# Top-k threshold search split between VectorE and ScalarE, with re-signed Winograd projection units built on accumulating DMA

A Trainium2 kernel in Tile, reviewed for correctness before it was run.

## The reference

~~~python
import math
import jax, jax.numpy as jnp
from jax import lax
import numpy as np
D_MODEL = 2048
BATCH = 1
SEQ = 1024
DEPTH = 1
W_A = D_MODEL // 2
DH_A = 128
H_A = W_A // DH_A
D_C = D_MODEL // 8
H_IDX = 16
D_IDX = 64
TOPK_MAX = 256
Q_BLOCK = 128
W_M = D_MODEL - W_A
H_M = 4
DV_M = W_M // H_M
DK_M = DV_M // 2
CONV_W = 4
CHUNK = 64
N_BUCKETS = 32
MAX_DIST = 128
ALPHA = (2 * DEPTH) ** 0.25
BETA = (8 * DEPTH) ** -0.25
LN_EPS = 1e-5
SPLITS = (
    W_A,
    D_C,
    W_A,
    H_IDX * D_IDX,
    D_IDX,
    H_IDX,
    H_M * DK_M,
    H_M * DK_M,
    W_M,
    H_M,
    H_M,
    W_M,
    W_M,
)
N_COLS = sum(SPLITS)
kernel_name = 'hymba_dsa_mlstm_deepnorm'
def layer_norm(x, g, b):
    xf = x.astype(jnp.float32)
    mu = jnp.mean(xf, axis=-1, keepdims=True)
    var = jnp.mean(jnp.square(xf - mu), axis=-1, keepdims=True)
    return ((xf - mu) * lax.rsqrt(var + LN_EPS) * g + b).astype(x.dtype)
def rms_norm(x, g):
    xf = x.astype(jnp.float32)
    return (xf * lax.rsqrt(jnp.mean(xf * xf, axis=-1, keepdims=True) + LN_EPS) * g).astype(x.dtype)
def causal_dwconv(x, w, b):
    T = x.shape[1]
    xp = jnp.pad(x, ((0, 0), (CONV_W - 1, 0), (0, 0)))
    return sum(w[j] * xp[:, j:j + T] for j in range(CONV_W)) + b
def t5_bucket(rel):
    max_exact = N_BUCKETS // 2
    n = jnp.maximum(rel, 0)
    nf = jnp.maximum(n, 1).astype(jnp.float32)
    large = max_exact + (jnp.log(nf / max_exact) / math.log(MAX_DIST / max_exact)
                         * (N_BUCKETS - max_exact)).astype(jnp.int32)
    large = jnp.minimum(large, N_BUCKETS - 1)
    return jnp.where(n < max_exact, n, large)
def dsa_attention(q_lat, ckv, q_idx, k_idx, w_idx, rel_bias):
    B, T = ckv.shape[:2]
    n_sel = min(TOPK_MAX, T // 4)
    nb = T // Q_BLOCK
    key_pos = jnp.arange(T)
    def block(args):
        qb, qib, wb, start = args
        qpos = start + jnp.arange(Q_BLOCK)
        sc = jnp.einsum('bqhd,bsd->bqhs', qib, k_idx)
        score = jnp.einsum('bqh,bqhs->bqs', wb, jax.nn.relu(sc)).astype(jnp.float32)
        causal = key_pos[None, :] <= qpos[:, None]
        score = jnp.where(causal[None], score, -jnp.inf)
        _, sel = lax.top_k(score, n_sel)
        c_sel = jax.vmap(lambda c, i: c[i])(ckv, sel)
        logits = jnp.einsum('bqhc,bqkc->bhqk', qb, c_sel).astype(jnp.float32) * (DH_A ** -0.5)
        rel = qpos[None, :, None] - sel
        bias = rel_bias[t5_bucket(rel)]
        logits = logits + jnp.transpose(bias, (0, 3, 1, 2)).astype(jnp.float32)
        logits = jnp.where((rel >= 0)[:, None], logits, -jnp.inf)
        p = jax.nn.softmax(logits, axis=-1).astype(ckv.dtype)
        return jnp.einsum('bhqk,bqkc->bqhc', p, c_sel)
    def to_blocks(a):
        return jnp.moveaxis(a.reshape((B, nb, Q_BLOCK) + a.shape[2:]), 1, 0)
    out = lax.map(block, (to_blocks(q_lat), to_blocks(q_idx), to_blocks(w_idx),
                          jnp.arange(nb) * Q_BLOCK))
    return jnp.moveaxis(out, 0, 1).reshape(B, T, H_A, D_C)
def mlstm_chunkwise(q, k, v, i_pre, f_pre):
    B, T, H, DK = q.shape
    DV = v.shape[-1]
    nc = T // CHUNK
    f32 = jnp.float32
    def chunks(a):
        a = a.reshape((B, nc, CHUNK, H) + a.shape[3:])
        return jnp.moveaxis(jnp.moveaxis(a, 1, 0), 3, 2)
    qc = chunks(q.astype(f32))
    kc = chunks(k.astype(f32) * (DK ** -0.5))
    vc = chunks(v.astype(f32))
    ic = chunks(i_pre.astype(f32))
    lfc = chunks(jax.nn.log_sigmoid(f_pre.astype(f32)))
    tri = jnp.tril(jnp.ones((CHUNK, CHUNK), dtype=bool))
    def step(carry, xs):
        C, n, m = carry
        qq, kk, vv, ii, lf = xs
        b = jnp.cumsum(lf, axis=-1)
        logD = jnp.where(tri, b[..., :, None] - b[..., None, :] + ii[..., None, :], -jnp.inf)
        g = b + m[..., None]
        m_t = jnp.maximum(jnp.max(logD, axis=-1), g)
        S = jnp.einsum('bhld,bhsd->bhls', qq, kk) * jnp.exp(logD - m_t[..., None])
        inter = jnp.exp(g - m_t)
        num = jnp.einsum('bhls,bhsv->bhlv', S, vv) + inter[..., None] * jnp.einsum('bhld,bhvd->bhlv', qq, C)
        den = jnp.sum(S, axis=-1) + inter * jnp.einsum('bhld,bhd->bhl', qq, n)
        h = num / jnp.maximum(jnp.abs(den), jnp.exp(-m_t))[..., None]
        bL = b[..., -1]
        a = bL[..., None] - b + ii
        m_new = jnp.maximum(bL + m, jnp.max(a, axis=-1))
        decay = jnp.exp(bL + m - m_new)
        wgt = jnp.exp(a - m_new[..., None])
        C_new = decay[..., None, None] * C + jnp.einsum('bhl,bhlv,bhld->bhvd', wgt, vv, kk)
        n_new = decay[..., None] * n + jnp.einsum('bhl,bhld->bhd', wgt, kk)
        return (C_new, n_new, m_new), h
    init = (jnp.zeros((B, H, DV, DK), f32), jnp.zeros((B, H, DK), f32), jnp.zeros((B, H), f32))
    _, hs = lax.scan(step, init, (qc, kc, vc, ic, lfc))
    return jnp.transpose(hs, (1, 0, 3, 2, 4)).reshape(B, T, H, DV).astype(q.dtype)
def setup_inputs(seed: int = 0) -> dict:
    key = jax.random.key(seed)
    ks = jax.random.split(key, 20)
    f32 = jnp.float32
    nrm = lambda k, s, sc: jax.random.normal(k, s, f32) * sc
    return {
        'x': nrm(ks[0], (BATCH, SEQ, D_MODEL), 1.0),
        'w_in': nrm(ks[1], (DEPTH, D_MODEL, N_COLS), D_MODEL ** -0.5),
        'b_igate': nrm(ks[2], (DEPTH, H_M), 0.1),
        'b_fgate': jnp.linspace(3.0, 6.0, H_M, dtype=f32)[None] + nrm(ks[3], (DEPTH, H_M), 0.1),
        'kv_norm_g': 1.0 + nrm(ks[4], (DEPTH, D_C), 0.02),
        'w_uk': nrm(ks[5], (DEPTH, H_A, DH_A, D_C), D_C ** -0.5),
        'w_uv': nrm(ks[6], (DEPTH, H_A, D_C, DH_A), D_C ** -0.5),
        'idx_k_ln_g': 1.0 + nrm(ks[7], (DEPTH, D_IDX), 0.02),
        'idx_k_ln_b': nrm(ks[8], (DEPTH, D_IDX), 0.02),
        'rel_bias': nrm(ks[9], (N_BUCKETS, H_A), 0.5),
        'conv_w': nrm(ks[10], (DEPTH, CONV_W, 2 * H_M * DK_M), CONV_W ** -0.5),
        'conv_b': nrm(ks[11], (DEPTH, 2 * H_M * DK_M), 0.01),
        'mh_norm_g': 1.0 + nrm(ks[12], (DEPTH, W_M), 0.02),
        'w_out': nrm(ks[13], (DEPTH, W_A + W_M, D_MODEL), BETA * (W_A + W_M) ** -0.5),
        'ln_g': 1.0 + nrm(ks[14], (DEPTH, D_MODEL), 0.02),
        'ln_b': nrm(ks[15], (DEPTH, D_MODEL), 0.02),
    }
def reference(x, w_in, b_igate, b_fgate, kv_norm_g, w_uk, w_uv, idx_k_ln_g, idx_k_ln_b,
              rel_bias, conv_w, conv_b, mh_norm_g, w_out, ln_g, ln_b):
    B, T, _ = x.shape
    offs = [int(o) for o in np.cumsum(SPLITS)[:-1]]
    for l in range(DEPTH):
        proj = x @ w_in[l]
        (q_a, c_kv, z_a, q_i, k_i, w_i, q_m, k_m, v_m,
         i_m, f_m, o_m, z_m) = jnp.split(proj, offs, axis=-1)
        c_kv = rms_norm(c_kv, kv_norm_g[l])
        q_lat = jnp.einsum('bthd,hdc->bthc', q_a.reshape(B, T, H_A, DH_A), w_uk[l])
        q_i = q_i.reshape(B, T, H_IDX, D_IDX) * (D_IDX ** -0.5)
        k_i = layer_norm(k_i, idx_k_ln_g[l], idx_k_ln_b[l])
        w_i = w_i * (H_IDX ** -0.5)
        o_lat = dsa_attention(q_lat, c_kv, q_i, k_i, w_i, rel_bias)
        y_a = jnp.einsum('bthc,hcd->bthd', o_lat, w_uv[l]).reshape(B, T, W_A) * jax.nn.silu(z_a)
        qk = jax.nn.silu(causal_dwconv(jnp.concatenate([q_m, k_m], axis=-1), conv_w[l], conv_b[l]))
        q_m, k_m = jnp.split(qk, 2, axis=-1)
        h_m = mlstm_chunkwise(q_m.reshape(B, T, H_M, DK_M), k_m.reshape(B, T, H_M, DK_M),
                              v_m.reshape(B, T, H_M, DV_M), i_m + b_igate[l], f_m + b_fgate[l])
        hf = h_m.astype(jnp.float32)
        mu = jnp.mean(hf, axis=-1, keepdims=True)
        var = jnp.mean(jnp.square(hf - mu), axis=-1, keepdims=True)
        h_m = ((hf - mu) * lax.rsqrt(var + LN_EPS)).reshape(B, T, W_M) * mh_norm_g[l]
        y_m = h_m.astype(x.dtype) * jax.nn.sigmoid(o_m) * jax.nn.silu(z_m)
        y = jnp.concatenate([y_a, y_m], axis=-1) @ w_out[l]
        x = layer_norm(ALPHA * x + y, ln_g[l], ln_b[l])
    return x
_drawn_inputs = setup_inputs
def setup_inputs(seed=0):
    import zlib
    import numpy as np
    out = dict(_drawn_inputs(seed))
    spreads = {}
    factors = {'b_igate': 64.0,
     'kv_norm_g': 34.225,
     'idx_k_ln_g': 8.0,
     'idx_k_ln_b': 8.0,
     'rel_bias': 5.226,
     'conv_b': 8.0,
     'mh_norm_g': 147.903,
     'ln_g': 21.59,
     'ln_b': 21.318}
    for name, (base, spread) in spreads.items():
        noise = np.random.default_rng([zlib.crc32(name.encode()), seed]).standard_normal(out[name].shape)
        drawn = base * np.exp(spread * noise) if base else spread * noise
        out[name] = __import__('jax').numpy.asarray(drawn.astype(out[name].dtype))
    for name, factor in factors.items():
        out[name] = (out[name] * factor).astype(out[name].dtype)
    return out
~~~

## The kernel before

This version passed the check below.

Parts that the change does not touch are left out, as marked.

~~~python
import math
from contextlib import ExitStack
from types import SimpleNamespace
import numpy as np
import concourse.bass as bass
import concourse.tile as tile
from concourse import mybir
F32 = mybir.dt.float32
F32R = mybir.dt.float32r
BF16 = mybir.dt.bfloat16
I32 = mybir.dt.int32
AF = mybir.ActivationFunctionType
OP = mybir.AluOpType
PSUM = bass.MemoryType.PSUM
DRAM = bass.MemoryType.DRAM
P = 128
T = 1024
D = 2048
KT = D // P
H_A = 8
DH = 128
D_C = 256
H_IDX = 16
D_IDX = 64
TOPK = 256
H_M = 4
DV = 256
DK = 128
L = 128
NCH = T // L
N_BUCKETS = 32
MAX_DIST = 128
ALPHA = 2.0 ** 0.25
EPS = 1e-5
BIG = 1e30
O_QA, O_C, O_ZA, O_QI, O_KI, O_WI = 0, 1024, 1280, 2304, 3328, 3392
O_QM, O_KM, O_VM, O_I, O_F, O_OM, O_ZM = 3408, 3920, 4432, 5456, 5460, 5464, 6488
G_QI = 0
G_ZA = 8
G_QA = 16
G_HEAD = 24
NG = 48
M_C, M_KI, M_WI, M_IF, NM = 0, 256, 320, 336, 344
S_LNG, S_LNB, S_BI, S_BF, S_KVG, S_CONV, S_MHG = 0, 1, 2, 3, 4, 6, 46
NS = 54
W0 = 256
NV = 768
CK = 4
NU = 19
S4, WB, WR, TB = 11, 4, 6, 3
W_PRIO, A_PRIO, X_PRIO, I_PRIO, O_PRIO = 3000, 1500, 1500, 100, 200
K_LAG, K_D = 3, 3
C_0, C_D = 3, 3
AHEAD, LAG = 1, 2
def group_columns():
# ... lines 56 to 61 left out
    for h in range(H_M):
        g = G_HEAD + 6 * h
        for j in range(2):
            cols[g + 2 + 2 * j] = O_OM + h * DV + j * P + r
            cols[g + 3 + 2 * j] = O_ZM + h * DV + j * P + r
        cols[g] = O_QM + h * DK + r
        cols[g + 1] = O_KM + h * DK + r
# ... lines 69 to 81 left out
def kernel_body(ctx, tc, a, out):
    nc = tc.nc
    vec, act, pool, pe, sync = nc.vector, nc.scalar, nc.gpsimd, nc.tensor, nc.sync
    def split(hi, lo, src):
        act.copy(hi, src)
        vec.tensor_tensor(lo, src, hi.bitcast(F32), op=OP.subtract)
    def mm3(ps, ah, al, bh, bl, start, stop):
        pe.matmul(ps, ah, bh, start=start, stop=False)
        pe.matmul(ps, ah, bl, start=False, stop=False)
        return pe.matmul(ps, al, bh, start=False, stop=stop)
    def refine_rsqrt(y, var, t):
        vec.reciprocal(y, t)
# ... lines 94 to 97 left out
    cp = ctx.enter_context(tc.tile_pool(name="cp", bufs=1))
    dp = ctx.enter_context(tc.tile_pool(name="dp", bufs=1, space=DRAM))
    ident = cp.tile([P, P], F32, name="ident")
    pool.memset(ident, 0.0)
    pool.affine_select(out=ident, in_=ident, compare_op=OP.not_equal, fill=1.0, base=0,
                       pattern=[[-1, P]], channel_multiplier=1)
    smalls = cp.tile([P, NS], F32, name="smalls")
    eps = cp.tile([P, 1], F32, name="eps")
    vec.memset(eps, EPS)
    ones = cp.tile([P, P], F32, name="ones")
    vec.memset(ones, 1.0)
    def urgent():
        return tc.high_priority(offset=W_PRIO)
    one_col = cp.tile([P, 4, 2], F32, name="one_col")
    zero_col = cp.tile([P, 4, 2], F32, name="zero_col")
    vec.memset(zero_col, 0.0)
    vec.memset(one_col, 0.0)
    vec.memset(one_col[:, :, 0:1], 1.0)
    def small(j, p=P):
        return smalls[0:p, j:j + 1]
    gate_a = dp.tile([8, P, T], F32, name="gate_a")
    qa_d = dp.tile([8, P, T], F32, name="qa_d")
    c_d = dp.tile([2, P, T], F32, name="c_d")
    y_d = dp.tile([KT, P, T], F32, name="y_d")
    v_d = dp.tile([2, 2, P, 4, 512], F32, name="v_d")
    part_d = dp.tile([NU, P, 2, T], F32, name="part_d")
    if_d = dp.tile([2 * H_M, T], F32, name="if_d")
    rows_d = dp.tile([H_M, 2, T], F32, name="rows_d")
    decay_d = dp.tile([H_M, NCH], F32, name="decay_d")
    bias_d = dp.tile([H_A, NV], F32, name="bias_d")
    vec_d = dp.tile([P, H_A, NV], F32, name="vec_d")
    mask_d = [dp.tile([P, (t + 1) * P], BF16, name=f"mask_d{t}") for t in range(8)]
    def bcast_rows(ap):
        return bass.AP(tensor=ap.tensor, offset=ap.offset, ap=[[0, P]] + list(ap.ap))
    sp = ctx.enter_context(tc.tile_pool(name="sp", bufs=1))
    wp = ctx.enter_context(tc.tile_pool(name="wp", bufs=1))
    def s4(name, shape=(P, T), dt=F32):
        return sp.tile(list(shape), dt, name=name, tag="s4", bufs=S4)
    def load_w(src, prio):
        sh = list(src.shape)
        with tc.high_priority(offset=prio):
            raw = wp.tile(sh, F32, name="wraw", tag="wraw", bufs=WR)
            sync.dma_start(raw, src)
            wh = wp.tile(sh, F32R, name="wh", tag="wh", bufs=WB)
            wl = wp.tile(sh, F32R, name="wl", tag="wl", bufs=WB)
            split(wh, wl, raw)
        return wh, wl
    ph = ctx.enter_context(ExitStack())
    xp = ph.enter_context(tc.tile_pool(name="xp", bufs=1))
    ss = ctx.enter_context(tc.tile_pool(name="ss", bufs=4, space=PSUM))
    pp = ph.enter_context(tc.tile_pool(name="pp", bufs=4, space=PSUM))
    def x_tile(name, shape=(P, 4, 512), dt=F32R):
        return xp.tile(list(shape), dt, name=name, tag="xs", bufs=16)
# ... lines 151 to 155 left out
    def bank(name, shape=(P, 512)):
        return ss.tile(list(shape), F32, name=name, tag="b")
    def load_x(k):
        raw = s4("xraw")
        n = 2 if k == 0 else 1
        for i in range(n):
            s = slice(i * T // n, (i + 1) * T // n)
            sync.dma_start(raw[:, s], a["xT"][k][:, s])
        for i, s in enumerate(halves):
            split(xh(k, i), xl(k, i), raw[:, s])
    halves = [slice(0, 512), slice(512, 1024)]
    def project(ps, wh, wl, k):
        for i in range(2):
            pe.matmul(ps[i], wh, xh(k, i), start=k == 0, stop=False)
        for i in range(2):
            pe.matmul(ps[i], wh, xl(k, i), start=False, stop=False)
        for i in range(2):
            last_mm[0] = pe.matmul(ps[i], wl, xh(k, i), start=False, stop=k == KT - 1)
    last_mm, marks = [None], []
    def pj():
        return pp.tile([P, 512], F32, name="pj")
    def group(g):
        ps = [pj() for _ in halves]
        for k0 in range(0, KT, CK):
            wh, wl = load_w(a["wg"][g, :, k0:k0 + CK, :], W_PRIO)
            for k in range(CK):
                project(ps, wh[:, k], wl[:, k], k0 + k)
                marks.append(last_mm[0])
        return ps
    def group_tokens(hp, half, order):
        ps = [pj() for _ in range(4)]
        for n, k in enumerate(order):
            wh, wl = load_w(a["wv"][hp, :, k, :], W_PRIO)
            for t in range(4):
                ts = slice(t * P, (t + 1) * P)
# ... lines 191 to 193 left out
        for u in range(2):
# ... lines 195 to 198 left out
            sync.dma_start(v_d[hp, half, :, 2 * u:2 * u + 2, :], v)
    def gate_attention(j, ps, z=None):
        z = s4("z") if z is None else z
        with urgent():
# ... lines 203 to 206 left out
    def narrow(t, j0=0, j1=NM):
        return mi[t // 3][:, t % 3, j0:j1]
    def project_narrow(ps, t, wh, wl, k):
        ts = slice(t % 4 * P, (t % 4 + 1) * P)
        ps = ps[:, 0:NM]
# ... lines 212 to 268 left out
    st8 = cp.tile([P, 8, 6], F32, name="st8")
    mv8 = cp.tile([P, 8, 2], F32, name="mv8")
    rs8 = cp.tile([P, 8], F32, name="rs8")
    tt8 = cp.tile([P, 8], F32, name="tt8")
# ... lines 273 to 292 left out
    wi = cp.tile([P, 8, H_IDX], F32, name="wi")
    for t in range(8):
        act.mul(wi[:, t], narrow(t, M_WI, M_IF), (D_IDX * H_IDX) ** -0.5)
    ssq = cp.tile([P, 8], F32, name="ssq")
# ... lines 297 to 322 left out
    gcol = cp.tile([P, NCH, 3, H_M], F32, name="gcol")
    dec = cp.tile([P, H_M, NCH], F32, name="dec")
    def gates():
# ... lines 326 to 352 left out
        vec.scalar_tensor_tensor(out=u, in0=irow, scalar=small(S_BI, H_M), in1=b,
                                 op0=OP.add, op1=OP.subtract)
        vec.memset(keep, 0.0)
        vec.tensor_copy(ch(keep)[:, 1:, 0:1], ch(b)[:, :-1, L - 1:L])
        R = neg
        vec.tensor_tensor_scan(out=R, data0=keep, data1=u, initial=0.0, op0=OP.add, op1=OP.max)
        mp = cp.tile([H_M, NCH], F32, name="mp")
        rl = cp.tile([H_M, NCH], F32, name="rl")
        dc = cp.tile([H_M, NCH], F32, name="dc")
        vec.memset(mp, 0.0)
        vec.tensor_copy(rl, ch(R)[:, :, L - 1:L].rearrange("p c o -> p (c o)"))
        vec.tensor_tensor(mp[:, 1:], rl[:, :-1], ch(b)[:, :-1, L - 1:L].rearrange("p c o -> p (c o)"),
                          op=OP.add)
        vec.tensor_tensor(dc, mp, rl, op=OP.subtract)
        act.activation(dc, dc, AF.Exp)
        sync.dma_start(decay_d[:], dc)
        sync.dma_start(dec, bcast_rows(decay_d[:]))
        sync.dma_start(rows_d[:, 0], R)
        it = keep
        vec.tensor_tensor(ch(it), mp.unsqueeze(2).broadcast_to([H_M, NCH, L]), ch(R), op=OP.subtract)
        act.activation(it, it, AF.Exp)
        sync.dma_start(rows_d[:, 1], it)
        st = s4("st", (96, T))
        pool.memset(st, 0.0)
        vec.tensor_copy(st[0:H_M], u)
        wg = frow
        vec.tensor_tensor(ch(wg), ch(u), rl.unsqueeze(2).broadcast_to([H_M, NCH, L]), op=OP.subtract)
        act.activation(st[32:32 + H_M], wg, AF.Exp)
        vec.tensor_tensor(b, b, R, op=OP.add)
        act.activation(st[64:64 + H_M], b, AF.Exp, scale=-1.0)
        return st
    def gate_columns(st):
        for half in range(2):
# ... lines 386 to 389 left out
            vec.tensor_copy(gcol[:, half * 4:half * 4 + 4],
                            ps[:, 0:384].rearrange("p (c k h) -> p c k h", k=3, h=32)[:, :, :, 0:H_M])
    sc = {}
    pack = s4("sc24")
    sc[2], sc[4] = pack[:, 0:384], pack[:, 384:1024]
    for t in (3, 5, 6, 7):
        sc[t] = s4(f"sc{t}")[:, 0:(t + 1) * P]
    def index_head(h, q):
        for t in range(2, 8):
# ... lines 399 to 401 left out
            for i in range(n):
                s = slice(i * (w // n), (i + 1) * (w // n))
                ps = bank("sc")[:, 0:w // n]
                lq = q[:, t * P - W0:(t + 1) * P - W0]
                pe.matmul(ps, lq, khh[:, s], start=True, stop=False)
                pe.matmul(ps, lq, kll[:, s], start=False, stop=True)
                act.activation(r[:, s], ps, AF.Relu)
            wcol = wi[:, t, h:h + 1]
            if h == 0:
                vec.tensor_scalar(sc[t], r, wcol, 0.0, op0=OP.mult, op1=OP.add)
            else:
                vec.scalar_tensor_tensor(out=sc[t], in0=r, scalar=wcol, in1=sc[t],
                                         op0=OP.mult, op1=OP.add)
            if h == H_IDX - 1:
                d = sc[t][:, t * P:(t + 1) * P]
                pool.affine_select(out=d, in_=d, compare_op=OP.is_ge, fill=-3e38, base=0,
                                   pattern=[[-1, P]], channel_multiplier=1)
    cnt = cp.tile([P, 6], F32, name="cnt")
    sgn = cp.tile([P, 6], I32, name="sgn")
    sel = cp.tile([P, 6], I32, name="sel")
    cand = cp.tile([P, 6], I32, name="cand")
    take = cp.tile([P, 6], I32, name="take")
    thr = cp.tile([P, 6], F32, name="thr")
    def count(th, op):
        for t in range(2, 8):
            junk = s4("junk", (P, T), BF16)[:, 0:(t + 1) * P]
            vec.tensor_scalar(junk, sc[t], 0.0 if th is None else th[:, t - 2:t - 1], 0.0,
                              op0=op, op1=OP.add, accum_out=cnt[:, t - 2:t - 1])
    def search_sign():
        count(None, OP.is_ge)
        vec.tensor_scalar(sgn, cnt, TOPK - 0.5, -1.0, op0=OP.is_lt, op1=OP.mult)
        vec.memset(sel, 0)
    def search_bit(bit):
        vec.scalar_tensor_tensor(out=cand, in0=sel, scalar=1 << bit, in1=sgn,
                                 op0=OP.bitwise_or, op1=OP.bitwise_xor)
        count(cand.bitcast(F32), OP.is_ge)
        vec.tensor_scalar(take, cnt, TOPK - 0.5, float(1 << bit), op0=OP.is_ge, op1=OP.mult)
        vec.tensor_tensor(sel, sel, take, op=OP.bitwise_or)
    need = cp.tile([P, 6], F32, name="need")
    def search_rest():
        vec.tensor_tensor(thr.bitcast(I32), sel, sgn, op=OP.bitwise_xor)
        count(thr, OP.is_gt)
        vec.tensor_scalar(need, cnt, -1.0, float(TOPK), op0=OP.mult, op1=OP.add)
    def select(t):
        if True:
            w = (t + 1) * P
            col = slice(t - 2, t - 1)
            eq = s4("eq", (P, T), BF16)[:, 0:w]
            vec.tensor_scalar(eq, sc[t], thr[:, col], None, op0=OP.is_equal)
            pre = s4("pre")[:, 0:w]
            vec.tensor_tensor_scan(out=pre, data0=ones[:, 0:1].broadcast_to([P, w]), data1=eq, initial=0.0,
                                   op0=OP.mult, op1=OP.add)
            vec.scalar_tensor_tensor(out=pre, in0=pre, scalar=need[:, col], in1=eq,
                                     op0=OP.is_le, op1=OP.mult)
            vec.scalar_tensor_tensor(out=pre, in0=sc[t], scalar=thr[:, col], in1=pre,
                                     op0=OP.is_gt, op1=OP.max)
            m = s4("m", (P, T), BF16)[:, 0:w]
            vec.tensor_scalar(m, pre, -BIG, BIG, op0=OP.mult, op1=OP.add)
            sync.dma_start(mask_d[t][:], m)
    steps = [search_sign] + [(lambda b=b: search_bit(b)) for b in range(30, -1, -1)]
    steps += [search_rest] + [(lambda t=t: select(t)) for t in range(2, 8)]
    def search(n):
        for _ in range(n):
            if steps:
                steps.pop(0)()
    oh = s4("oh", (N_BUCKETS, NV))
    sync.dma_start(oh, a["onehot"])
    rb = cp.tile([N_BUCKETS, H_A], F32, name="rb")
    sync.dma_start(rb, a["rel_bias"])
    vb = s4("vb", (H_A, NV))
    for i in range(2):
        ps = bank("vb")[0:H_A, 0:NV // 2]
        s = slice(i * NV // 2, (i + 1) * NV // 2)
        pe.matmul(ps, rb, oh[:, s], start=True, stop=True)
        vec.tensor_copy(vb[:, s], ps)
    sync.dma_start(bias_d[:], vb)
# ... lines 478 to 480 left out
    for j in range(8):
# ... lines 482 to 484 left out
        else:
            group_tokens(0, 0, natural)
        with tc.high_priority(offset=I_PRIO), tc.issue_after(marks[n + 3].ins):
            for i in range(2):
                index_head(2 * j + i, q[i])
        if j < 7:
            q = index_queries(nxt)
    search(3)
    group_tokens(0, 1, natural)
    search(5)
    group_tokens(1, 0, late_first)
    search(5)
    def x_raw(k):
        raw = s4("xraw")
        sync.dma_start(raw, a["xT"][k])
        return raw
    X = {"a11": xb[0, 0], "a12": xb[1, 0], "a22": xb[1, 1]}
    top, bot = halves
    def x_sums(names):
        for n in names:
            X[n] = (x_tile("xh"), x_tile("xl"))
        for k in range(4):
            ra, rb = x_raw(k), x_raw(4 + k)
            u = s4("u", (P, 2, 512))
            if names[0] == "s1":
                pool.tensor_tensor(u[:, 0], ra[:, bot], rb[:, bot], op=OP.add)
                pool.tensor_tensor(u[:, 1], u[:, 0], ra[:, top], op=OP.subtract)
            else:
                pool.tensor_tensor(u[:, 1], ra[:, top], ra[:, bot], op=OP.subtract)
                pool.tensor_tensor(u[:, 0], rb[:, top], rb[:, bot], op=OP.subtract)
                pool.tensor_tensor(u[:, 0], u[:, 0], u[:, 1], op=OP.add)
            for i, n in enumerate(names):
                split(X[n][0][:, k], X[n][1][:, k], u[:, i])
    def x_forms_second():
        raws = [x_raw(8 + k) for k in range(8)]
        X = {}
        def form(name, srcs):
            X[name] = (x_tile("xh"), x_tile("xl"))
            for k in range(4):
                split(X[name][0][:, k], X[name][1][:, k], srcs[k])
        def sums(f0, f1, op, out=None):
            out = out or [t[:, i] for t in (s4("u", (P, 2, 512)), s4("u", (P, 2, 512))) for i in range(2)]
            for o, i0, i1 in zip(out, f0, f1):
                pool.tensor_tensor(o, i0, i1, op=op)
            return out
        a11, a21 = [[r[:, s] for r in raws[0:4]] for s in halves]
        a12, a22 = [[r[:, s] for r in raws[4:8]] for s in halves]
        form("a11", a11)
        form("a12", a12)
        s1 = sums(a21, a22, OP.add)
        form("s1", s1)
        s2 = sums(s1, a11, OP.subtract, s1)
        form("s2", s2)
        form("s4", sums(a12, s2, OP.subtract, a12))
        form("s3", sums(a11, a21, OP.subtract, a11))
        form("a22", a22)
        return X
    class Unit:
        def __init__(self, i, g, second, X):
            self.i, self.g, self.second, self.X = i, g, second, X
            self.raw = {}
            self.res = x_tile("res", (P, 2, T), F32)
            if second:
                with urgent():
                    sync.dma_start(self.res, part_d[i])
        def block(self, q, n):
            if (q, n) not in self.raw:
                r = wp.tile([P, 4, P], F32, name="wraw", tag="wraw", bufs=WR)
                k0 = 4 * (q + 2 * self.second)
                sync.dma_start(r, a["wg"][self.g + n, :, k0:k0 + 4, :])
                self.raw[q, n] = r
            return self.raw[q, n]
        def weights(self, name):
            with urgent():
                b11, b21 = self.block(0, 0), self.block(1, 0)
                if name in ("b11", "b21"):
                    src, eng = (b11, vec) if name == "b11" else (b21, vec)
                else:
                    b12 = self.block(0, 1)
                    if name == "t1":
                        src, eng = wp.tile([P, 4, P], F32, name="wraw", tag="wraw", bufs=WR), vec
                        pool.tensor_tensor(src, b12, b11, op=OP.subtract)
                    else:
                        b22 = self.block(1, 1)
                        if name == "t2":
                            pool.tensor_tensor(b12, b22, b12, op=OP.subtract)
                            pool.tensor_tensor(b11, b12, b11, op=OP.add)
                            src, eng = b11, vec
                        elif name == "b22":
                            src, eng = b22, vec
                        elif name == "t3":
                            src, eng = b12, pool
                        else:
                            pool.tensor_tensor(b21, b21, b11, op=OP.subtract)
                            src, eng = b21, pool
                wh = wp.tile([P, 4, P], F32R, name="wh", tag="wh", bufs=WB)
                wl = wp.tile([P, 4, P], F32R, name="wl", tag="wl", bufs=WB)
                act.copy(wh, src)
                eng.tensor_tensor(wl, src, wh.bitcast(F32), op=OP.subtract)
            return wh, wl
        def product(self, ps, wname, xname, start):
            wh, wl = self.weights(wname)
            fh, fl = self.X[xname]
            for k in range(4):
                for n, (w, x) in enumerate(((wh, fh), (wh, fl), (wl, fh))):
                    last_mm[0] = pe.matmul(ps, w[:, k], x[:, k], start=start and k == 0 and n == 0,
                                           stop=k == 3 and n == 2, skip_group_check=True)
                if k % 2:
                    marks.append(last_mm[0])
        def add(self, dst, ps, first):
            with urgent():
                if first and not self.second:
                    act.copy(dst, ps)
                else:
                    vec.tensor_tensor(dst, ps, dst, op=OP.add)
        def begin(self):
            self.pa = pj()
            self.product(self.pa, "b11", "a11", True)
            self.add(self.res[:, 0, 0:512], self.pa, True)
        def middle(self):
            r, pa, pb = self.res, self.pa, bank("pb")
            self.product(pb, "b21", "a12", True)
            self.add(r[:, 0, 0:512], pb, False)
            pc = pj()
            self.product(pc, "t1", "s1", True)
            self.add(r[:, 1, 512:], pc, True)
            self.product(pa, "t2", "s2", False)
            self.add(r[:, 1, 0:512], pa, True)
            self.product(pc, "b22", "s4", False)
            self.add(r[:, 1, 0:512], pc, False)
            self.product(pa, "t3", "s3", False)
            self.add(r[:, 1, 512:], pa, False)
        def end(self):
            self.product(self.pa, "t4", "a22", False)
            self.add(self.res[:, 0, 512:], self.pa, True)
            if not self.second:
                sync.dma_start(part_d[self.i], self.res)
    heads = [[G_HEAD + 6 * h + 2 * j for j in range(3)] for h in range(H_M)]
    others = [G_ZA + j for j in (2, 4, 6)] + [G_QA + j for j in (0, 2, 4, 6)]
    sequence = []
    for h in range(H_M):
        sequence += [heads[h][0]] + others[2 * h:2 * h + 2] + heads[h][1:]
    assert len(sequence) == NU
    begun = {}
    def unit(i, second, X):
        for j in (i, i + 1):
            if j == i + 1:
                begun[i].middle()
            if j < NU and j not in begun:
                begun[j] = Unit(j, sequence[j], second, X)
                begun[j].begin()
        u = begun.pop(i)
        u.end()
        return u.res
    with tc.high_priority(offset=X_PRIO):
        x_sums(("s1", "s2"))
    group_tokens(1, 1, late_first)
    with tc.high_priority(offset=X_PRIO):
        x_sums(("s4", "s3"))
    search(4)
    for i in range(NU):
        unit(i, False, X)
        search(2)
        if i == 8:
            gate_rows = gates()
        if i == 12:
            with tc.issue_after(last_mm[0].ins):
                gate_columns(gate_rows)
    with tc.high_priority(offset=X_PRIO):
        X = x_forms_second()
# ... lines 655 to 659 left out
    def conv(ps, col, name):
        x0 = s4(name)
        with tc.high_priority(offset=I_PRIO):
            act.activation(x0, ps, AF.Identity, bias=small(col + 4), scale=small(col + 3))
            for d in range(1, 4):
                vec.scalar_tensor_tensor(out=x0[:, d:], in0=ps[:, 0:T - d], scalar=small(col + 3 - d),
# ... lines 666 to 668 left out
    def mlstm_gate(h, j, r):
        with tc.high_priority(offset=I_PRIO):
            for i, fn in enumerate((AF.Sigmoid, AF.Silu)):
                act.activation(r[:, i], r[:, i], fn)
# ... lines 673 to 676 left out
    def other(g, r):
        for i in range(2):
            if g < G_QA:
                gate_attention(g - G_ZA + i, [r[:, i, s] for s in halves], r[:, i])
            else:
                with tc.high_priority(offset=I_PRIO):
                    act.mul(r[:, i], r[:, i], -DH ** -0.5)
                sync.dma_start(qa_d[g - G_QA + i], r[:, i])
    def mlstm_store(h, j, hs, sg):
# ... lines 686 to 691 left out
    def mlstm_half(h, half, n, q, k):
        s = halves[half]
        ri = s4("ri", (P, 2, 512))
        sync.dma_start(ri, bcast_rows(rows_d[h, :, s]))
        pool.affine_select(out=ri[:, 0].rearrange("p (c l) -> p c l", l=L),
                           in_=ri[:, 0].rearrange("p (c l) -> p c l", l=L),
                           compare_op=OP.is_ge, fill=BIG, base=0,
                           pattern=[[0, 4], [1, L]], channel_multiplier=-1)
        pq = s4("pq", (P, 2, 512))
        for c in range(4):
            cs = slice(c * L, (c + 1) * L)
            act.activation(pq[:, 0, cs], ri[:, 0, cs], AF.Exp, scale=-1.0,
                           bias=gcol[:, half * 4 + c, 0, h:h + 1])
        with after(n):
            pt = bank("ktp")
            for c in range(4):
# ... lines 708 to 710 left out
            for c in range(4):
                cs = slice((half * 4 + c) * L, (half * 4 + c + 1) * L)
                pe.matmul(ps[:, c * L:(c + 1) * L], k[:, cs], q[:, cs], start=True, stop=True)
        kw = s4("kw", (P, 4, DK))
        vec.tensor_tensor(kw, pt.rearrange("p (c d) -> p c d", d=DK),
# ... lines 716 to 723 left out
        return pqh, pql, kws
    def split_values(h, half):
        raw = s4("vraw", (P, 4, DV))
        sync.dma_start(raw, v_d[h // 2, half, :, :, h % 2 * DV:(h % 2 + 1) * DV])
        vh, vl = s4("vh", (P, 4, DV + 2), F32R), s4("vl", (P, 4, DV + 2), F32R)
        split(vh[:, :, 0:DV], vl[:, :, 0:DV], raw)
        vec.tensor_copy(vh[:, :, DV:DV + 2], one_col)
        vec.tensor_copy(vl[:, :, DV:DV + 2], zero_col)
        return vh, vl
    def mlstm(h):
        i = 5 * h
        r = unit(i, True, X)
        q = conv(r[:, 0], S_CONV + 5 * h, "q")
        k = conv(r[:, 1], S_CONV + 5 * (H_M + h), "k")
        vec.tensor_scalar(k, k, DK ** -0.5, None, op0=OP.mult)
        if h:
            stores(h - 1)
        more = others[2 * h:2 * h + 2]
        i += 1
        for n, g in enumerate(more):
            m = len(marks)
            r = unit(i + n, True, X)
            if n == len(more) - 1:
                parts = [mlstm_half(h, half, m + K_LAG + K_D * half, q, k) for half in range(2)]
            other(g, r)
        i += len(more)
        state = None
        hs, gates_ = [], []
        for half in range(2):
            vh, vl = split_values(h, half)
            n = len(marks)
            gates_.append(mlstm_gate(h, half, unit(i + half, True, X)))
            pqh, pql, kws = parts[half]
            num = s4("num", (P, 4, DV + 1))
            for c in range(4):
                cc = half * 4 + c
                cs = slice(c * L, (c + 1) * L)
                v = vh[:, c], vl[:, c]
                m = n + C_0 + C_D * c
                pn = bank("num")[:, 0:DV + 2]
                with after(m):
                    mm3(pn, pqh[:, 0, cs], pql[:, 0, cs], *v, True, cc == 0)
                    if cc:
                        mm3(pn, pqh[:, 1, cs], pql[:, 1, cs], sh, sl, False, True)
                act.copy(num[:, c], pn[:, 0:DV + 1])
                if cc == NCH - 1:
                    break
                pu = bank("up")[:, 0:DV + 2]
                with after(m):
                    mm3(pu, kws[:, 0, c], kws[:, 1, c], *v, True, True)
                if cc == 0:
                    state = sp.tile([P, DV + 2], F32, name="state")
# ... lines 776 to 779 left out
                sh = sp.tile([P, DV + 2], F32R, name="sh")
                sl = sp.tile([P, DV + 2], F32R, name="sl")
                split(sh, sl, state)
            st = sp.tile([P, 4, 6], F32, name="st6", bufs=2)
            mv = sp.tile([P, 4, 2], F32, name="mv", bufs=2)
            for c in range(4):
                vec.bn_stats(st[:, c], num[:, c, 0:DV])
                vec.bn_aggr(mv[:, c], st[:, c])
            def c4(name):
                return sp.tile([P, 4], F32, name=name, bufs=2)
            den, rd, rs, tt, vv = c4("den"), c4("rd"), c4("rs"), c4("tt"), c4("vv4")
            mean, var = mv[:, :, 0], mv[:, :, 1]
            vec.scalar_tensor_tensor(out=den, in0=num[:, :, DV], scalar=-1.0, in1=num[:, :, DV],
                                     op0=OP.mult, op1=OP.max)
            vec.tensor_tensor(den, den, gcol[:, half * 4:half * 4 + 4, 2, h], op=OP.max)
            vec.reciprocal(rd, den)
            vec.tensor_tensor(vv, rd, rd, op=OP.mult)
            vec.tensor_tensor(vv, vv, var, op=OP.mult)
            act.activation(tt, vv, AF.Sqrt, bias=eps)
            refine_rsqrt(rs, vv, tt)
            vec.tensor_tensor(rs, rs, rd, op=OP.mult)
            vec.scalar_tensor_tensor(out=tt, in0=mean, scalar=-1.0, in1=rs, op0=OP.mult, op1=OP.mult)
            for c in range(4):
                vec.tensor_scalar(num[:, c, 0:DV], num[:, c, 0:DV], rs[:, c:c + 1], tt[:, c:c + 1],
                                  op0=OP.mult, op1=OP.add)
            hs.append(num)
        return hs, gates_
    def latent():
        ch, cl = [], []
        for j in range(2):
            raw = s4("craw2")
            sync.dma_start(raw, c_d[j])
            ch.append(s4("ch", dt=F32R))
            cl.append(s4("cl", dt=F32R))
            split(ch[j], cl[j], raw)
        return ch, cl
    def keys(h):
        uh, ul = load_w(a["w_uk"][h], A_PRIO)
        if h % 2:
            kh = ap.tile([P, T], F32R, name="kh", bufs=1)
            kl = ap.tile([P, T], F32R, name="kl", bufs=1)
# ... lines 821 to 830 left out
    def queries(h):
        raw = s4("qraw")
        sync.dma_start(raw, qa_d[h])
        qh = s4("qh", dt=F32R)
        ql = s4("ql", dt=F32R)
        split(qh, ql, raw)
        return qh, ql
    done = {}
# ... lines 839 to 848 left out
    lp = ctx.enter_context(tc.tile_pool(name="lp", bufs=4, space=PSUM))
    op = ctx.enter_context(tc.tile_pool(name="op", bufs=1))
    HT = T // 2
    yh, yl = {}, {}
    def load_y(q, half, pool_):
        with tc.high_priority(offset=O_PRIO):
            i = half, q
            yh[i] = pool_.tile([P, 2, HT], F32R, name=f"yh{q}")
            yl[i] = pool_.tile([P, 2, HT], F32R, name=f"yl{q}")
            for k in range(2):
                raw = wp.tile([P, HT], F32, name="wraw", tag="wraw", bufs=WR)
                sync.dma_start(raw, y_d[2 * q + k, :, half * HT:(half + 1) * HT])
                split(yh[i][:, k], yl[i][:, k], raw)
    with ExitStack() as ph:
        ap = ph.enter_context(tc.tile_pool(name="ap", bufs=2))
        def head_inputs(h):
            tb = ap.tile([P, 640], F32, name="tb")
            src = vec_d[:, h]
            sync.dma_start(tb, bass.AP(tensor=src.tensor, offset=src.offset + 127,
                                       ap=[[H_A * NV - 1, P], [1, 640]]))
            gt = ap.tile([P, T], F32, name="gt")
# ... lines 870 to 872 left out
        diagonal = [[ap.tile([P, 512], F32R, name=f"{n}{i}", bufs=1) for n in ("dh", "dl")] for i in range(2)]
        for pair in diagonal:
            for d in pair:
                pool.memset(d[:, 0:P].bitcast(F32), 0.0)
        head_0 = head_inputs(0)
        mask = []
        for t in range(8):
            w = max((t + 1) * P, 256)
            m = ap.tile([P, w], BF16, name=f"mask{t}", bufs=1)
# ... lines 882 to 888 left out
        def values(hp):
            uh, ul = load_w(a["w_uv"][hp], A_PRIO)
            vh, vl = [], []
            for b2 in range(4):
# ... lines 893 to 897 left out
                vh.append(ap.tile([P, 2, 256], F32R, name=f"vh{b2}", bufs=1))
                vl.append(ap.tile([P, 2, 256], F32R, name=f"vl{b2}", bufs=1))
                split(vh[b2], vl[b2], ps)
            return vh, vl
        def weights(p, qk, tb):
            kh, kl, qh, ql = qk
            pr = []
            for t in (2 * p, 2 * p + 1):
# ... lines 906 to 908 left out
                lg = ap.tile([P, T], F32, name="lg", bufs=6)
                nm = ap.tile([P, 512], F32, name="nm", bufs=3)
                off = 384 if t == 0 else 512 - ws
                pool.tensor_tensor(nm[:, 0:ws], mask[t][:, w - ws:w], tb[:, off:off + ws], op=OP.add)
                mn = ap.tile([P, n], F32, name="mn", bufs=6)
                for i in range(n):
                    s = slice(i * ws, (i + 1) * ws)
                    ps = lp.tile([P, 512], F32, name="lps")[:, 0:ws]
# ... lines 917 to 922 left out
                sm = ap.tile([P, 2], F32, name="sm", bufs=6)
# ... lines 924 to 930 left out
        def turn(b):
# ... lines 932 to 935 left out
            else:
                first = 0
                b.th = ap.tile([P, 512], F32R, name="th", bufs=TB)
                b.tl = ap.tile([P, 512], F32R, name="tl", bufs=TB)
# ... lines 940 to 994 left out
    oq = ctx.enter_context(tc.tile_pool(name="oq", bufs=1))
    ln = []
    for half in range(2):
        z = []
        for t in range(4):
            r0 = half * HT + t * P
            z.append([s4("z") for _ in range(2)])
            for i in range(2):
                (pool if half else sync).dma_start(z[t][i], a["x"][r0:r0 + P, i * T:(i + 1) * T])
        def product(ps, t, kt, wh, wl, n):
            ts = slice(t * P, (t + 1) * P)
            return mm3(ps, yh[half, kt // 2][:, kt % 2, ts], yl[half, kt // 2][:, kt % 2, ts], wh, wl,
# ... lines 1007 to 1011 left out
        def norm(t):
            mv = oq.tile([P, 2], F32, name="mv", bufs=2)
            vec.bn_aggr(mv, st[t])
            rs = oq.tile([P, 1], F32, name="rs", bufs=2)
            tt = oq.tile([P, 1], F32, name="tt", bufs=2)
            nmean = oq.tile([P, 1], F32, name="nmean")
# ... lines 1018 to 1034 left out
        st = [oq.tile([P, 4, 6], F32, name="st", bufs=6) for _ in range(4)]
        order = list(range(8, 16)) + list(range(8))
        def load_wo(cb, kt):
            if half == 0 and cb == 0:
                return load_w(a["wo"][cb, :, kt], O_PRIO)
            with tc.high_priority(offset=O_PRIO):
                raw = wp.tile([P, 512], F32, name="wraw", tag="wraw", bufs=WR)
                sync.dma_start(raw, a["wo"][cb, :, kt])
                wh = oq.tile([P, 512], F32R, name=f"woh{kt}")
                wl = oq.tile([P, 512], F32R, name=f"wol{kt}")
                split(wh, wl, raw)
            return wh, wl
        for cb in range(4):
            last = half == 1 and cb == 3
            if last:
                ws = [load_wo(cb, kt) for kt in order]
                for t in range(4):
                    ps = (lp.tile([P, 512], F32, name="lps") if t % 2 else bank("zps"))
# ... lines 1053 to 1057 left out
            ps = [bank("zps") if cb % 2 else lp.tile([P, 512], F32, name="lps") for _ in range(4)]
# ... lines 1059 to 1078 left out
def layout(inputs):
# ... lines 1080 to 1094 left out
    s[:, S_LNG] = np.tile(f["idx_k_ln_g"][0], 2)
    s[:, S_LNB] = np.tile(f["idx_k_ln_b"][0], 2)
# ... lines 1097 to 1114 left out
def kernel(**inputs):
# ... lines 1116 to 1119 left out
    aps = {k: nc.dram_tensor(k, v.shape, mybir.dt.from_np(v.dtype), kind="ExternalInput").ap()
           for k, v in arrays.items()}
    out = nc.dram_tensor("out", (T, D), F32, kind="ExternalOutput").ap()
# ... lines 1123 to 1127 left out
~~~

## The change

The change takes load off VectorE and GpSimd. The top 13 magnitude bits of the top-256 threshold are still found by VectorE counts. The lower 18 bits come from ScalarE `Sign` activations with an accumulator, followed by a one-ulp correction in `search_step`, and the search is spread more thinly over the projection units. The Winograd products are re-signed so that every weight form is a plain sum, which lets accumulating DMAs build the forms and add the first-half partial result.

~~~diff
--- before.py
+++ after.py
@@ -45,8 +45,9 @@
 NS = 54
 W0 = 256
 NV = 768
 CK = 4
+LOW_BITS = 18
 NU = 19
 S4, WB, WR, TB = 11, 4, 6, 3
 W_PRIO, A_PRIO, X_PRIO, I_PRIO, O_PRIO = 3000, 1500, 1500, 100, 200
 K_LAG, K_D = 3, 3
@@ -107,13 +108,8 @@
     ones = cp.tile([P, P], F32, name="ones")
     vec.memset(ones, 1.0)
     def urgent():
         return tc.high_priority(offset=W_PRIO)
-    one_col = cp.tile([P, 4, 2], F32, name="one_col")
-    zero_col = cp.tile([P, 4, 2], F32, name="zero_col")
-    vec.memset(zero_col, 0.0)
-    vec.memset(one_col, 0.0)
-    vec.memset(one_col[:, :, 0:1], 1.0)
     def small(j, p=P):
         return smalls[0:p, j:j + 1]
     gate_a = dp.tile([8, P, T], F32, name="gate_a")
     qa_d = dp.tile([8, P, T], F32, name="qa_d")
@@ -421,8 +417,13 @@
     sel = cp.tile([P, 6], I32, name="sel")
     cand = cp.tile([P, 6], I32, name="cand")
     take = cp.tile([P, 6], I32, name="take")
     thr = cp.tile([P, 6], F32, name="thr")
+    low = cp.tile([P, 6], I32, name="low")
+    high = cp.tile([P, 6], I32, name="high")
+    bound = cp.tile([P, 6], F32, name="bound")
+    for t in range(2, 8):
+        vec.memset(bound[:, t - 2:t - 1], (t + 1) * P - 2 * TOPK + 1.5)
     def count(th, op):
         for t in range(2, 8):
             junk = s4("junk", (P, T), BF16)[:, 0:(t + 1) * P]
             vec.tensor_scalar(junk, sc[t], 0.0 if th is None else th[:, t - 2:t - 1], 0.0,
@@ -457,10 +458,35 @@
                                      op0=OP.is_gt, op1=OP.max)
             m = s4("m", (P, T), BF16)[:, 0:w]
             vec.tensor_scalar(m, pre, -BIG, BIG, op0=OP.mult, op1=OP.add)
             sync.dma_start(mask_d[t][:], m)
-    steps = [search_sign] + [(lambda b=b: search_bit(b)) for b in range(30, -1, -1)]
-    steps += [search_rest] + [(lambda t=t: select(t)) for t in range(2, 8)]
+    def signs(th):
+        for t in range(2, 8):
+            junk = s4("junk", (P, T), BF16)[:, 0:(t + 1) * P]
+            act.activation(junk, sc[t], AF.Sign, scale=-1.0, bias=th[:, t - 2:t - 1],
+                           accum_out=cnt[:, t - 2:t - 1])
+    def search_bit_signs(bit):
+        vec.scalar_tensor_tensor(out=cand, in0=sel, scalar=1 << bit, in1=sgn,
+                                 op0=OP.bitwise_or, op1=OP.bitwise_xor)
+        signs(cand.bitcast(F32))
+        vec.tensor_tensor(take, cnt, bound, op=OP.is_le)
+        vec.scalar_tensor_tensor(out=sel, in0=take, scalar=bit, in1=sel,
+                                 op0=OP.logical_shift_left, op1=OP.bitwise_or)
+    def search_step():
+        vec.tensor_tensor(thr.bitcast(I32), sel, sgn, op=OP.bitwise_xor)
+        count(thr, OP.is_gt)
+        vec.tensor_scalar(take, cnt, TOPK - 0.5, None, op0=OP.is_ge)
+        vec.tensor_scalar(low, sel, 0xffff, None, op0=OP.bitwise_and)
+        vec.tensor_scalar(high, sel, 16, None, op0=OP.logical_shift_right)
+        vec.tensor_tensor(low, low, take, op=OP.add)
+        vec.tensor_scalar(take, low, 16, None, op0=OP.logical_shift_right)
+        vec.tensor_tensor(high, high, take, op=OP.add)
+        vec.tensor_scalar(low, low, 0xffff, None, op0=OP.bitwise_and)
+        vec.scalar_tensor_tensor(out=sel, in0=high, scalar=16, in1=low,
+                                 op0=OP.logical_shift_left, op1=OP.bitwise_or)
+    steps = [search_sign] + [(lambda b=b: search_bit(b)) for b in range(30, LOW_BITS - 1, -1)]
+    steps += [(lambda b=b: search_bit_signs(b)) for b in range(LOW_BITS - 1, -1, -1)]
+    steps += [search_step, search_rest] + [(lambda t=t: select(t)) for t in range(2, 8)]
     def search(n):
         for _ in range(n):
             if steps:
                 steps.pop(0)()
@@ -506,14 +532,14 @@
         for k in range(4):
             ra, rb = x_raw(k), x_raw(4 + k)
             u = s4("u", (P, 2, 512))
             if names[0] == "s1":
-                pool.tensor_tensor(u[:, 0], ra[:, bot], rb[:, bot], op=OP.add)
-                pool.tensor_tensor(u[:, 1], u[:, 0], ra[:, top], op=OP.subtract)
+                vec.tensor_tensor(u[:, 0], ra[:, bot], rb[:, bot], op=OP.subtract)
+                vec.tensor_tensor(u[:, 1], u[:, 0], ra[:, top], op=OP.subtract)
             else:
-                pool.tensor_tensor(u[:, 1], ra[:, top], ra[:, bot], op=OP.subtract)
-                pool.tensor_tensor(u[:, 0], rb[:, top], rb[:, bot], op=OP.subtract)
-                pool.tensor_tensor(u[:, 0], u[:, 0], u[:, 1], op=OP.add)
+                vec.tensor_tensor(u[:, 1], ra[:, top], ra[:, bot], op=OP.subtract)
+                vec.tensor_tensor(u[:, 0], rb[:, top], rb[:, bot], op=OP.subtract)
+                vec.tensor_tensor(u[:, 0], u[:, 0], u[:, 1], op=OP.subtract)
             for i, n in enumerate(names):
                 split(X[n][0][:, k], X[n][1][:, k], u[:, i])
     def x_forms_second():
         raws = [x_raw(8 + k) for k in range(8)]
@@ -524,64 +550,57 @@
                 split(X[name][0][:, k], X[name][1][:, k], srcs[k])
         def sums(f0, f1, op, out=None):
             out = out or [t[:, i] for t in (s4("u", (P, 2, 512)), s4("u", (P, 2, 512))) for i in range(2)]
             for o, i0, i1 in zip(out, f0, f1):
-                pool.tensor_tensor(o, i0, i1, op=op)
+                vec.tensor_tensor(o, i0, i1, op=op)
             return out
         a11, a21 = [[r[:, s] for r in raws[0:4]] for s in halves]
         a12, a22 = [[r[:, s] for r in raws[4:8]] for s in halves]
         form("a11", a11)
         form("a12", a12)
-        s1 = sums(a21, a22, OP.add)
+        s1 = sums(a21, a22, OP.subtract)
         form("s1", s1)
         s2 = sums(s1, a11, OP.subtract, s1)
         form("s2", s2)
-        form("s4", sums(a12, s2, OP.subtract, a12))
+        form("s4", sums(a12, s2, OP.add, a12))
         form("s3", sums(a11, a21, OP.subtract, a11))
         form("a22", a22)
         return X
     class Unit:
         def __init__(self, i, g, second, X):
             self.i, self.g, self.second, self.X = i, g, second, X
             self.raw = {}
             self.res = x_tile("res", (P, 2, T), F32)
-            if second:
-                with urgent():
-                    sync.dma_start(self.res, part_d[i])
-        def block(self, q, n):
-            if (q, n) not in self.raw:
+        def load(self, q, n, more=None):
+            if (q, n, more) not in self.raw:
                 r = wp.tile([P, 4, P], F32, name="wraw", tag="wraw", bufs=WR)
                 k0 = 4 * (q + 2 * self.second)
                 sync.dma_start(r, a["wg"][self.g + n, :, k0:k0 + 4, :])
-                self.raw[q, n] = r
-            return self.raw[q, n]
+                if more:
+                    k0 = 4 * (more[0] + 2 * self.second)
+                    pool.dma_start(r, a["wg"][self.g + more[1], :, k0:k0 + 4, :], accum_op=OP.add)
+                self.raw[q, n, more] = r
+            return self.raw[q, n, more]
         def weights(self, name):
             with urgent():
-                b11, b21 = self.block(0, 0), self.block(1, 0)
-                if name in ("b11", "b21"):
-                    src, eng = (b11, vec) if name == "b11" else (b21, vec)
+                sums = pool if self.second else vec
+                if name == "b11":
+                    src = self.load(0, 0)
+                elif name == "b21":
+                    src = self.load(1, 0)
+                elif name == "b22":
+                    src = self.load(1, 1)
+                elif name == "t3":
+                    src = self.load(1, 1, (0, 1))
                 else:
-                    b12 = self.block(0, 1)
-                    if name == "t1":
-                        src, eng = wp.tile([P, 4, P], F32, name="wraw", tag="wraw", bufs=WR), vec
-                        pool.tensor_tensor(src, b12, b11, op=OP.subtract)
-                    else:
-                        b22 = self.block(1, 1)
-                        if name == "t2":
-                            pool.tensor_tensor(b12, b22, b12, op=OP.subtract)
-                            pool.tensor_tensor(b11, b12, b11, op=OP.add)
-                            src, eng = b11, vec
-                        elif name == "b22":
-                            src, eng = b22, vec
-                        elif name == "t3":
-                            src, eng = b12, pool
-                        else:
-                            pool.tensor_tensor(b21, b21, b11, op=OP.subtract)
-                            src, eng = b21, pool
+                    src = self.load(0, 0, (0, 1))
+                    if name != "t1":
+                        sums.tensor_tensor(src, src, self.load(1, 1 if name == "t2" else 0), op=OP.add)
                 wh = wp.tile([P, 4, P], F32R, name="wh", tag="wh", bufs=WB)
                 wl = wp.tile([P, 4, P], F32R, name="wl", tag="wl", bufs=WB)
                 act.copy(wh, src)
-                eng.tensor_tensor(wl, src, wh.bitcast(F32), op=OP.subtract)
+                (pool if name == "t3" and self.second else vec).tensor_tensor(
+                    wl, src, wh.bitcast(F32), op=OP.subtract)
             return wh, wl
         def product(self, ps, wname, xname, start):
             wh, wl = self.weights(wname)
             fh, fl = self.X[xname]
@@ -590,36 +609,40 @@
                     last_mm[0] = pe.matmul(ps, w[:, k], x[:, k], start=start and k == 0 and n == 0,
                                            stop=k == 3 and n == 2, skip_group_check=True)
                 if k % 2:
                     marks.append(last_mm[0])
-        def add(self, dst, ps, first):
+        def add(self, dst, ps, first=False, minus=False):
             with urgent():
-                if first and not self.second:
+                if not first:
+                    vec.tensor_tensor(dst, dst, ps, op=OP.subtract if minus else OP.add)
+                elif minus:
+                    act.mul(dst, ps, -1.0)
+                else:
                     act.copy(dst, ps)
-                else:
-                    vec.tensor_tensor(dst, ps, dst, op=OP.add)
         def begin(self):
             self.pa = pj()
             self.product(self.pa, "b11", "a11", True)
             self.add(self.res[:, 0, 0:512], self.pa, True)
         def middle(self):
             r, pa, pb = self.res, self.pa, bank("pb")
             self.product(pb, "b21", "a12", True)
-            self.add(r[:, 0, 0:512], pb, False)
+            self.add(r[:, 0, 0:512], pb)
             pc = pj()
             self.product(pc, "t1", "s1", True)
             self.add(r[:, 1, 512:], pc, True)
             self.product(pa, "t2", "s2", False)
-            self.add(r[:, 1, 0:512], pa, True)
+            self.add(r[:, 1, 0:512], pa, True, True)
             self.product(pc, "b22", "s4", False)
-            self.add(r[:, 1, 0:512], pc, False)
+            self.add(r[:, 1, 0:512], pc)
             self.product(pa, "t3", "s3", False)
-            self.add(r[:, 1, 512:], pa, False)
+            self.add(r[:, 1, 512:], pa, minus=True)
         def end(self):
             self.product(self.pa, "t4", "a22", False)
             self.add(self.res[:, 0, 512:], self.pa, True)
             if not self.second:
                 sync.dma_start(part_d[self.i], self.res)
+            else:
+                pool.dma_start(self.res, part_d[self.i], accum_op=OP.add)
     heads = [[G_HEAD + 6 * h + 2 * j for j in range(3)] for h in range(H_M)]
     others = [G_ZA + j for j in (2, 4, 6)] + [G_QA + j for j in (0, 2, 4, 6)]
     sequence = []
     for h in range(H_M):
@@ -643,9 +666,9 @@
         x_sums(("s4", "s3"))
     search(4)
     for i in range(NU):
         unit(i, False, X)
-        search(2)
+        search(1)
         if i == 8:
             gate_rows = gates()
         if i == 12:
             with tc.issue_after(last_mm[0].ins):
@@ -726,10 +749,11 @@
         raw = s4("vraw", (P, 4, DV))
         sync.dma_start(raw, v_d[h // 2, half, :, :, h % 2 * DV:(h % 2 + 1) * DV])
         vh, vl = s4("vh", (P, 4, DV + 2), F32R), s4("vl", (P, 4, DV + 2), F32R)
         split(vh[:, :, 0:DV], vl[:, :, 0:DV], raw)
-        vec.tensor_copy(vh[:, :, DV:DV + 2], one_col)
-        vec.tensor_copy(vl[:, :, DV:DV + 2], zero_col)
+        pool.memset(vh[:, :, DV:DV + 1].bitcast(F32), 1.0)
+        pool.memset(vh[:, :, DV + 1:DV + 2].bitcast(F32), 0.0)
+        pool.memset(vl[:, :, DV:DV + 2].bitcast(F32), 0.0)
         return vh, vl
     def mlstm(h):
         i = 5 * h
         r = unit(i, True, X)
@@ -799,10 +823,10 @@
             refine_rsqrt(rs, vv, tt)
             vec.tensor_tensor(rs, rs, rd, op=OP.mult)
             vec.scalar_tensor_tensor(out=tt, in0=mean, scalar=-1.0, in1=rs, op0=OP.mult, op1=OP.mult)
             for c in range(4):
-                vec.tensor_scalar(num[:, c, 0:DV], num[:, c, 0:DV], rs[:, c:c + 1], tt[:, c:c + 1],
-                                  op0=OP.mult, op1=OP.add)
+                act.activation(num[:, c, 0:DV], num[:, c, 0:DV], AF.Identity, scale=rs[:, c:c + 1],
+                               bias=tt[:, c:c + 1])
             hs.append(num)
         return hs, gates_
     def latent():
         ch, cl = [], []
~~~

## The check

The check is the build for the chip, then a run in the instruction-level simulator with its race detector on. The run must end, and the outputs must be finite and agree with the reference within bounds. The ways it can end:

A. it passes
B. a data race: two accesses to the same memory (SBUF, PSUM or DRAM) that nothing orders, a PSUM bank conflict among them
C. a semaphore race: a wait that different increments can meet, or an increment or clear that is not ordered with a wait and can change what the wait sees
D. deadlock or hang: instructions wait on each other for ever, whether the build finds the cycle, the simulator stops, or the run times out
E. NaN or inf turns up in an output or on the way
F. wrong values: finite, but they differ from the reference by more than the check allows
G. a read of memory that was never written or still holds another tile's data, or an access out of bounds
H. the build refuses the kernel: no space, an operand or instruction that the hardware rules do not allow, or a check of the builder such as low-precision accumulation
I. the chip stops the program with an error

## The review, before the run

**Search step count (least trusted).** `steps` now holds:
- `search_sign`: 1
- `search_bit` for bits 30..18: 13
- `search_bit_signs` for bits 17..0: 18
- `search_step` and `search_rest`: 2
- `select(2)` to `select(7)`: 6

That is 40 in all, against 39 before. The visible calls are `search(3)`, `search(5)`, `search(5)` and `search(4)`, which make 17, plus one per trip of `for i in range(NU)` with `NU = 19`. The total is 36. The old `search(2)` gave 17 + 38 = 55, and the `if steps:` guard absorbed the surplus.

After 36 pops, `select(2)` and `select(3)` have run, while `select(4)` to `select(7)` are still in the list. Those four closures hold the only visible `sync.dma_start(mask_d[t][:], m)` for t = 4..7. The attention phase allocates `mask{t}` for all eight t, and its elided lines must fill those of t = 4..7 from `mask_d`. So four DRAM tiles would be read with no writer.

**Could elided code drain the list?** Everything from `search(3)` to `x_forms_second()` is shown, so a drain could only come later. `x_forms_second` keeps eight `xraw` and two `u` tiles live on tag `s4`, ten of `S4 = 11`. With selects still to come, `sc24`, `sc5`, `sc6` and `sc7` would hold four more. The eighth `xraw` could get no slot, and the select scratch comes later in the same tag's order, so a late drain would deadlock over slots. With no drain, the `sc` tiles release after their last accessor and the build proceeds. Neither path gives a correct kernel.

**Sign count.** The accumulator gives lt − gt = w − eq − 2·gt, and `bound` is w − 510.5. Taking a bit therefore requires 2·gt + eq ≥ 511, which implies gt + eq ≥ 256, so the search never overshoots. Ties can make it miss the exact value, for example gt = 254 with eq = 2. It then ends one ulp low, and `search_step` adds one. The carry is split at 16 bits, so VectorE's adds stay below 2^24. Safe.

**Winograd signs.** With s1 = a21−a22, s2 = s1−a11, s3 = a11−a21, s4 = a12+s2 and t1 = b11+b12, t2 = t1+b22, t3 = b22+b12, t4 = t2+b21:
- −(P1+P6)+P5+P3 = a11·b12+a12·b22.
- P5−(P1+P6+P7) = a21·b12+a22·b22.
- The final `pa` is a21·b11+a22·b21.

All are right, and both X builders agree.

**Weight tiles.** `load` keys include `more`, so plain b11 and the sum b11+b12 are separate tiles. The in-place adds for t2 and t4 follow the earlier splits by tracked write-after-read. Five `wraw` tiles per unit fit `WR = 6`, because every release belongs to earlier code. Safe.

**Accumulating DMAs.** They are fp32 to fp32 and issued from GpSimd, where the Trainium skill's page "DMA: Bandwidth & Descriptors" places accumulation. They write the same tile as the preceding load or adds, so the dependency is tracked. `part_d[i]` was stored in the first pass. Safe.

**PSUM.** `pa` and `pc` are still read between accumulations exactly as before, and each VectorE add has one PSUM operand. Safe.

**Augmented columns.** `pool.memset(...bitcast(F32))` on an F32R tile already appears for `diagonal`, and 0 and 1 are exact. Columns DV and DV+1 are both written in `vh` and `vl`. Safe.

**Normalisation on ScalarE.** `Identity` with per-partition scale and bias matches the old multiply-add.

**SBUF space.** Three `[P, 6]` tiles replace two 32-byte ones, so the net growth is tens of bytes at most. Small risk.

The unwritten masks could also surface as NaN, since unwritten memory is NaN-filled. The cause is a read of never-written memory.

Chances: A 6%, B 2%, C 1%, D 14%, E 20%, F 4%, G 45%, H 7%, I 1%.
Forecast: G.

## The result

The version produced NaN or inf.

~~~text
NonfiniteError: mask_d4_85 has 81920 nan elements, 100%
~~~

## The repair

A later version passed the same check. Against the failing version:

~~~diff
--- before.py
+++ after.py
@@ -661,19 +661,19 @@
         return u.res
     with tc.high_priority(offset=X_PRIO):
         x_sums(("s1", "s2"))
     group_tokens(1, 1, late_first)
     with tc.high_priority(offset=X_PRIO):
         x_sums(("s4", "s3"))
     search(4)
     for i in range(NU):
         unit(i, False, X)
-        search(1)
+        search(1 if i < 13 else 2)
         if i == 8:
             gate_rows = gates()
         if i == 12:
             with tc.issue_after(last_mm[0].ins):
                 gate_columns(gate_rows)
     with tc.high_priority(offset=X_PRIO):
         X = x_forms_second()
     def after(n):
         ctx = ExitStack()
~~~

## Why

The fault is the line `search(1)` inside `for i in range(NU)`, set against a list of steps that the same change made one longer. `search(n)` pops at most n entries from `steps`, and in the code shown the threshold and the masks for t = 2 to 7 advance only through those pops.

The list now holds these entries:
- `search_sign`: 1
- `search_bit` for bits 30 down to 18: 13
- `search_bit_signs` for bits 17 down to 0: 18
- `search_step` and `search_rest`: 2
- `select(t)` for t = 2 to 7: 6

That makes 40. Before the change it was 1 + 31 + 1 + 6 = 39.

The pops shown are `search(3)`, `search(5)`, `search(5)` and `search(4)`, which make 17, and then one on each of the `NU = 19` trips, which gives 36. Entries 1 to 34 are the search itself. Entries 35 and 36 are `select(2)` and `select(3)`. `select(4)` to `select(7)` are never called. The old loop gave 17 + 38 = 55 pops for 39 entries, and `if steps:` quietly absorbed the surplus. The same test is equally quiet about a shortfall, because nothing in the code shown checks that the list is empty.

Each `select(t)` ends in `sync.dma_start(mask_d[t][:], m)`, the only visible write of those DRAM tiles for t = 4 to 7. The first mask without a writer is therefore `mask_d[4]`, named by `name=f"mask_d{t}"`. The simulator fills memory that was never written with NaN. The tile is `[P, (t + 1) * P]`, which is 128 × 640 = 81920 elements. The message reports exactly that: `mask_d4_85 has 81920 nan elements, 100%`. Every element is NaN, as in a tile of which no part was ever written. The tile number also fits 36 pops: one more would have run `select(4)`, and one fewer would have left `mask_d[3]` unwritten too.

The repair is one line, `search(1 if i < 13 else 2)`. It gives 13 × 1 + 6 × 2 = 25 pops in the loop and 42 in all, against 40 entries. After trip 12 the count is 30. It reaches 40 at i = 17, so the trip i = 18 finds the list empty. All six `select` calls now run, and the masks are written inside the first-pass loop, before `x_forms_second`. This cures the fault rather than silencing the check, because the missing writes now exist. The other lines in the repair's diff are unchanged context.

The later version passed with the rest of the change intact: the `Sign` counts, `search_step`, the re-signed Winograd forms, the accumulating DMAs and the ScalarE normalisation. None of these is at fault.

The message does not say which instruction met the NaN. The lines that load the mask tiles for attention are left out. By the same count `mask_d[5]` to `mask_d[7]` were unwritten as well, but the message names only `mask_d[4]`.

## On a chip

By the code it would do harm: the masks of query blocks 4 to 7 are never computed, so attention for rows 512 to 1023 would add whatever bytes the DRAM tiles happened to hold. The result would be wrong unless those bytes happened to be the right masks, and it would not necessarily be NaN. No skill page says what unwritten HBM contains.

## The review in hindsight

The review found the cause. The deciding step was counting `steps` (40) against the visible `search` calls (36), which left `select(4)` to `select(7)` unrun and named four DRAM tiles "read with no writer". The repair confirms that count.

It chose the wrong letter. It wrote "The unwritten masks could also surface as NaN, since unwritten memory is NaN-filled", then put G at 45% and E at 20% because "The cause is a read of never-written memory." That took the kind of cause for the form of the first report without asking how this particular memory would be caught. Each `mask_d{t}` is a DRAM tile in `dp`, and no earlier tile in the shown code shares its place. `mask_d[4]` is a plain DRAM buffer of BF16 full of NaN fill, which a finiteness check would report. That pointed to E before any run.

Its checks of the sign count, the carry, the Winograd signs, the accumulating DMAs and the `wraw` slots agree with the later version, which kept those lines and passed; the pass does not show that the tie case was exercised.

## What to carry to other kernels

When work is queued as a list of steps and drained by calls scattered through other loops, recount entries against pops whenever either side changes. A guard such as `if steps:` hides a shortfall as well as a surplus, so the last entries can vanish without an error at build time. Check first what the last entries write: here they were the only visible writers of four DRAM tiles, and the run reported one of those tiles, all NaN, as non-finite.
